# A change to a kernel

A Trainium2 kernel in raw Bass for eight cores. Each change is traced through the code before it is run; then its result is given, and at the end why.

## The inputs

From the reference program:

~~~python
D_MODEL = 1024
BATCH = 8
SEQ = 4096
DEPTH = 1
DEC_BATCH = 2
DEC_SEQ = 8192
GRID_W = 64
MIX_WIDTH = D_MODEL
ATTN_WIDTH = MIX_WIDTH // 2
FOURIER_WIDTH = MIX_WIDTH - ATTN_WIDTH
HEAD_DIM = 64
N_Q_HEADS = ATTN_WIDTH // HEAD_DIM
N_KV_HEADS = 2
GQA_GROUP = N_Q_HEADS // N_KV_HEADS
KV_WIDTH = N_KV_HEADS * HEAD_DIM
N_FOURIER_GROUPS = 4
FOURIER_GROUP_DIM = FOURIER_WIDTH // N_FOURIER_GROUPS
ROPE_THETA = 10000.0
Q_BLOCK = 128
EPS = 1e-6
SPLITS = [ATTN_WIDTH,
          ATTN_WIDTH + KV_WIDTH,
          ATTN_WIDTH + 2 * KV_WIDTH,
          2 * ATTN_WIDTH + 2 * KV_WIDTH,
          2 * ATTN_WIDTH + 2 * KV_WIDTH + FOURIER_WIDTH]
IN_WIDTH = 2 * ATTN_WIDTH + 2 * KV_WIDTH + 2 * FOURIER_WIDTH
def setup_inputs(seed: int = 0) -> dict:
    key = jax.random.key(seed)
    ks = jax.random.split(key, 10)
    f32 = jnp.float32
    x_prompt = jax.random.normal(ks[0], (BATCH, SEQ, D_MODEL), f32)
    x_sample = jax.random.normal(ks[1], (DEC_BATCH, DEC_SEQ, D_MODEL), f32)
    ln_w = 1.0 + 0.02 * jax.random.normal(ks[2], (DEPTH, D_MODEL), f32)
    w_in = jax.random.normal(ks[3], (DEPTH, D_MODEL, IN_WIDTH), f32) * D_MODEL ** -0.5
    q_norm = 1.0 + 0.02 * jax.random.normal(ks[4], (DEPTH, HEAD_DIM), f32)
    k_norm = 1.0 + 0.02 * jax.random.normal(ks[5], (DEPTH, HEAD_DIM), f32)
    w_fourier = jax.random.normal(ks[6], (DEPTH, N_FOURIER_GROUPS, FOURIER_GROUP_DIM, FOURIER_GROUP_DIM), f32) * FOURIER_GROUP_DIM ** -0.5
    b_fourier = 0.02 * jax.random.normal(ks[7], (DEPTH, N_FOURIER_GROUPS, FOURIER_GROUP_DIM), f32)
    w_out = jax.random.normal(ks[8], (DEPTH, MIX_WIDTH, D_MODEL), f32) * MIX_WIDTH ** -0.5
    final_norm = 1.0 + 0.02 * jax.random.normal(ks[9], (D_MODEL,), f32)
    return {"x_prompt": x_prompt, "x_sample": x_sample, "ln_w": ln_w, "w_in": w_in,
            "q_norm": q_norm, "k_norm": k_norm, "w_fourier": w_fourier, "b_fourier": b_fourier,
            "w_out": w_out, "final_norm": final_norm}
~~~

## The kernel

This version passes the check below. Parts that the changes do not touch are left out, as marked.

~~~python
import contextlib
import numpy as np
import ml_dtypes
import concourse.bass as bass
import concourse.mybir as mybir
from concourse.bass_utils import run_bass_kernel_spmd
F32 = mybir.dt.float32
BF16 = mybir.dt.bfloat16
AF = mybir.ActivationFunctionType
ALU = mybir.AluOpType
AX = mybir.AxisListType
bf = ml_dtypes.bfloat16
D = 1024
INW = 2304
EPS = 1e-6
N_CORES = 8
def rope_tab(tok):
    tok = np.asarray(tok)
    row = (tok // 64).astype(np.float32)
    col = (tok % 64).astype(np.float32)
    inv = (np.float32(10000.0) ** (-np.arange(0, 32, 2, dtype=np.float32) / np.float32(32))).astype(np.float32)
    ang = np.concatenate([row[..., None] * inv, col[..., None] * inv], axis=-1).astype(np.float32)
    return np.concatenate([np.cos(ang), np.sin(ang)], axis=-1).astype(np.float32)
def pair(J, c):
    return (0, J // 2) if c == 0 else (c, J - c)
def chunk_cols(J, c):
    a, b = pair(J, c)
    n = 128 // J
    if c:
        return [(a + m * J, ri) for m in range(n) for ri in (0, 1)]
    cols = [(0, 0), (64, 0)]
    for k in [m * J for m in range(1, n)] + [b + m * J for m in range(n)]:
        if k < 64:
            cols += [(k, 0), (k, 1)]
    return cols
def stage1_cols(J, chunks):
    p = np.arange(128)
    out = []
    for c in chunks:
        for k1, ri in chunk_cols(J, c):
            a = 2 * np.pi * p * k1 / 128.0
            out.append(-np.sin(a) if ri else np.cos(a))
    return np.stack(out, 1) / np.sqrt(128.0)
def stage2_mat(J, c, tiles):
    S = 128 * J
# ... lines 46 to 67 left out
def cs_mats():
    c = np.arange(128)
    a = 2 * np.pi * np.outer(c, c) / 128.0
    return (np.cos(a) / np.sqrt(128.0)).astype(np.float32), (np.sin(a) / np.sqrt(128.0)).astype(np.float32)
NP, NS, NT, NOWN = 32, 64, 96, 48
NC_P, NCH = 16, 24
def is_p(T):
    return T < NP
def nkt(C):
    return NP if C < NC_P else NS
SIZES = (2, 2)
S_BASE = (0, SIZES[0])
ACC = sum(SIZES)
BG = list(range(ACC + 2, 8))
UNITS = [(C, hp, kt) for C in range(NCH) for hp in range(4) for kt in range(nkt(C))]
GROUPS = []
# ... lines 84 to 88 left out
NG = len(GROUPS)
GROUP_OF = {u: i for i, g in enumerate(GROUPS) for u in g}
UNIT_NO = {u: n for n, u in enumerate(UNITS)}
PARTS = {"tr": 2, "kv": 4, "u": 8, "q": 8, "ga": 8, "gf": 8, "out": 8}
COST = {"tr": 225, "kv": 218, "u": 216, "y1": 216, "kt": 110, "q": 216, "qt": 220, "ga": 216, "gf": 218,
        "fx": 432, "fo": 436, "yt": 220, "out": 216}
def parts(*x):
    return [x + (n,) for n in range(PARTS[x[0]])]
def last_part(x):
    return x[-1] == PARTS[x[0]] - 1
def pass1(lo, hi):
    first = [("st", lo), ("st", lo + 1), ("h", lo), ("st", lo + 2), ("h", lo + 1)] + parts("tr", lo)
    its = []
    for T in range(lo, hi):
        it = []
        if T % 2 == 0:
            it.append(("rk", T // 2))
        if T + 3 < hi:
            it.append(("st", T + 3))
        if T + 2 < hi:
            it.append(("h", T + 2))
        if T + 1 < hi:
            it += parts("tr", T + 1)
        it += parts("kv", T) + parts("u", T)
        K = T // 2
        if T % 2 and T - lo >= 3:
            it.append(("kt", K - 1))
        if T > lo:
            it.append(("y1", T - 1))
        if T % 2:
            it.append(("kq", K))
        elif T > lo:
            it.append(("kn", K - 1))
        its.append(it)
    K = (hi - 1) // 2
    last = [("y1", hi - 1), ("kn", K), ("kt", K)]
    return first, its, last
def window(C):
    B, N = 2 * (C - 1), 2 * (C + 1)
    prev, nxt = C > 0, C + 1 < NCH
    out = []
    def add(cond, *es):
        if cond:
            out.extend(es)
    if C == 0:
        out += [("wc", 16), ("wc", 17), ("wc", 18), ("wc", 19)] + parts("ga", 0) + parts("ga", 1)
    add(nxt, ("rq", N), ("rq", N + 1))
    add(True, ("yl", C))
    add(prev, ("yt", B))
    add(True, *parts("gf", C, 0))
    add(prev, ("yt", B + 1))
    add(True, *parts("gf", C, 1))
    add(nxt, ("hl", C + 1))
    add(True, ("fx", C, 0))
    add(prev, *parts("out", B, 0))
    add(True, ("fx", C, 1))
    add(prev, *parts("out", B, 1))
    add(True, ("fo", C, 0))
    add(prev, ("os", B))
    add(nxt, *parts("q", N))
    add(True, ("fx", C, 2))
    add(prev, ("of", B), *parts("out", B + 1, 0))
    add(nxt, ("qn", N))
    add(True, ("fx", C, 3))
    add(prev, *parts("out", B + 1, 1))
    add(True, ("fo", C, 1))
    add(prev, ("os", B + 1))
    add(nxt, *parts("q", N + 1), *parts("ga", N), ("qt", N))
    add(prev, ("of", B + 1))
    add(nxt, ("qn", N + 1), *parts("ga", N + 1), ("qt", N + 1))
    if C == 0:
        k = 20
        late = []
        for i, x in enumerate(out):
            late.append(x)
            if i > 24 and k < 28 and (x[0] not in PARTS or last_part(x)):
                late.append(("wc", k))
                k += 1
        out = late
        assert k == 28
    return out
def tail(C):
    B = 2 * C
    return ([("yt", B), ("yt", B + 1)] + parts("out", B, 0) + parts("out", B, 1) + [("os", B)]
            + parts("out", B + 1, 0) + [("of", B)] + parts("out", B + 1, 1) + [("os", B + 1), ("of", B + 1)])
def cost(x):
    return COST.get(x[0], 0)
def merge(main, side):
    def frac(xs):
        tot = float(sum(cost(x) for x in xs)) or 1.0
        c, out = 0.0, []
        for x in xs:
            more = x[0] in PARTS and x[-1] > 0
            out.append((out[-1][0] if more else c / tot, x))
            c += cost(x)
        return out
    both = [(f, 0, n, x) for n, (f, x) in enumerate(frac(main))] + [(f, 1, n, x) for n, (f, x) in enumerate(frac(side))]
    both.sort()
    return [x for _, _, _, x in both]
def make_plan():
    plan = []
    first, its, last = pass1(0, NP)
    plan += first[:3] + [("wc", k) for k in range(8)] + first[3:]
    for T, it in enumerate(its):
        plan += it
        if 16 <= T < 24:
            plan.append(("wc", 8 + T - 16))
        if T == 2:
            plan.append(("hl", 0))
        if T == 20:
            plan += [("rq", 0), ("rq", 1)]
        if T == 26:
            plan += parts("q", 0)
        if T == 27:
            plan += parts("q", 1) + [("qn", 0)]
        if T == 28:
            plan += [("qn", 1)]
        if T == 30:
            plan += [("qt", 0), ("qt", 1)]
    plan += last
    side_first, side_its, side_last = pass1(NP, NT)
    side = side_first + [x for it in side_its for x in it] + side_last
    total = float(sum(cost(x) for x in side))
    sides = [[] for _ in range(NC_P)]
    c, w = 0.0, 0
    for x in side:
        if not (x[0] in PARTS and x[-1] > 0):
            w = min(NC_P - 1, int(c / total * (NC_P - 0.2)))
        sides[w].append(x)
        c += cost(x)
    bg = []
    for C in range(NCH):
        m = merge(window(C), sides[C]) if C < NC_P else window(C)
        lo, hi = GROUP_OF[C, 0, 0], GROUP_OF[C, 3, nkt(C) - 1]
        tot = float(sum(cost(x) for x in m))
        c, span = 0.0, hi - lo - 6
        at = {}
        for x in m:
            at.setdefault(lo + 3 + int(c / tot * span), []).append(x)
            c += cost(x)
        bg.append(at)
    for i in range(NG):
        plan.append(("A", i))
        for at in bg:
            plan += at.get(i, [])
    plan += tail(NCH - 1)
    return plan
def place_loads(plan, slots):
    first, last = {}, {}
    for n, x in enumerate(plan):
        if x[0] == "st":
            first["x", x[1]] = n
        elif x[0] == "h":
            last["x", x[1]] = n
        elif x[0] == "wc":
            first["w", x[1]] = last["w", x[1]] = n
        elif x[:1] == ("out",) and x[2:] == (0, 0):
            first["r", x[1]] = n
        elif x[0] == "of":
            last["r", x[1]] = n
    free = [(-1, s) for s in range(slots)]
    holder = [None] * slots
    at, slot, before = {}, {}, {}
    for key in sorted(first, key=lambda k: first[k]):
        free.sort()
        pos, s = free.pop(0)
        assert pos < first[key], (key, pos, first[key])
        at.setdefault(pos, []).append(key)
        slot[key], before[key] = s, holder[s]
        holder[s] = key
        free.append((last[key], s))
    out = [("xl", k) for k in at.get(-1, [])]
    for n, x in enumerate(plan):
        out.append(x)
        out += [("xl", k) for k in at.get(n, [])]
    return out, slot, before
NX = 4
PLAN, XSLOT, XBEFORE = place_loads(make_plan(), NX)
XVAL, STORED = {}, {}
# ... lines 268 to 277 left out
BANK, BEFORE, LAST_USE = {}, {}, {}
_n, _banks = 0, list(range(8))
for _x in PLAN:
    if _x[0] == "A" and len(_banks) == 8:
        PRE_USE = dict(LAST_USE)
# ... lines 283 to 286 left out
    elif _x[0] in PARTS and _x[-1] == 0:
        _key = _x[:-1]
    if _key is not None:
        BANK[_key] = _banks[_n % len(_banks)]
# ... lines 291 to 293 left out
GATE = {}
# ... lines 295 to 297 left out
def freed(use):
# ... lines 299 to 308 left out
        return "kT", use[1] + 1
    if k == "q":
        return "qx", use[1] + 1
    if k == "qt":
        return "qT", use[1] + 1
    if k in ("ga", "gf"):
        return "gs", GATE[use] + 1
    if k == "fx":
        return "xT", 4 * use[1] + use[2] + 1
    if k == "fo":
        return "fo", 2 * (2 * use[1] + use[2]) + 2
    if k == "yt":
        return "yTa", use[1] + 1
    return "ra", 2 * use[1] + use[2] + 1
def build():
    nc = bass.Bass("TRN2", target_bir_lowering=False)
    def din(name, shape, dt=F32):
        return nc.dram_tensor(name, list(shape), dt, kind="ExternalInput").ap()
# ... lines 327 to 340 left out
    yp_d = nc.dram_tensor("yp", [NP, 128, D], F32, kind="ExternalOutput").ap()
    yo_d = nc.dram_tensor("yo", [16, 128, D], F32, kind="ExternalOutput").ap()
    hts = nc.dram_tensor("hts", [NOWN, 128, D], BF16, kind="Internal").ap()
    ysp = nc.dram_tensor("ysp", [128, NP, 512], BF16, kind="Internal").ap()
    yss = nc.dram_tensor("yss", [32, NS, 512], BF16, kind="Internal").ap()
    st = contextlib.ExitStack()
    ARENA_BYTES = 207 * 1024
    arena = st.enter_context(nc.sbuf_tensor("arena", [128, ARENA_BYTES // 4], F32))
    psum = st.enter_context(nc.psum_tensor("psum", [128, 4096], F32))
    off = [0]
    def get(shape, dt):
        n = int(np.prod(shape))
        size = (n * (4 if dt == F32 else 2) + 31) // 32 * 32
        a = arena[:, off[0] // 4:(off[0] + size) // 4]
        off[0] += size
        assert off[0] <= ARENA_BYTES, off[0]
        if dt != F32:
            a = a.bitcast(dt)
        a = a[:, 0:n]
        if len(shape) == 2:
            a = a.rearrange("p (a b) -> p a b", b=shape[1])
        elif len(shape) == 3:
            a = a.rearrange("p (a b c) -> p a b c", b=shape[1], c=shape[2])
        return a
    names = ("consts_in ident_ones ident nh vones qc_mm qc wc st sq1 ms rs h trm hT kvm kx vx um ue ym ye "
             "ksq kss kms krs kn kr ktm kT qzero qm qx qsq qss qms qrs qn qr qtm qT gam th gs gfm fxm xT fom fo "
             "qk ex pv rc y ytm yTa om ra bn osq oss oms ors yo").split()
    S = {n: st.enter_context(nc.semaphore(n)) for n in names}
    for n, k in (("x_in", NX), ("stored", NX), ("hs", 3), ("hl", 1), ("rk_in", 2), ("rq_in", 2), ("yw", 2), ("yl", 2)):
        for i in range(k):
            S[n, i] = st.enter_context(nc.semaphore("%s%d" % (n, i)))
    ident = get((128,), BF16)
# ... lines 373 to 385 left out
    kT = {0: get((NP * 128,), BF16), 1: get((NS * 128,), BF16)}
    vx = {0: get((NP, 2, 65), BF16), 1: get((NS, 2, 65), BF16)}
    xb = [get((D,), F32) for _ in range(NX)]
    hb = [get((D,), BF16) for _ in range(2)]
    hT = [get((8, 128), BF16) for _ in range(3)]
    stt_ = [get((16,), F32) for _ in range(4)]
    kxf = [get((256,), F32) for _ in range(2)]
    ksq = get((256,), F32)
# ... lines 394 to 401 left out
    qsq = get((512,), F32)
    qta, qtb = get((256,), F32), get((256,), F32)
    qb = [get((512,), BF16) for _ in range(2)]
    qst = [get((24,), F32) for _ in range(2)]
    rqt = [get((64,), F32) for _ in range(2)]
    qT = [get((4, 512), BF16) for _ in range(2)]
    sga = [get((2, 512), BF16) for _ in range(2)]
    sgf = get((4, 256), BF16)
    th = get((512,), F32)
    pT = [get((512 * max(SIZES),), BF16) for _ in range(3)]
    yb2 = get((2, 512), BF16)
    yTa = get((4, 256), BF16)
    yTf = [get((4, 256), BF16) for _ in range(2)]
    mtb = [get((2, 512), BF16) for _ in range(2)]
    y1b = [get((2, 512), BF16) for _ in range(2)]
    xT = [get((512,), BF16) for _ in range(4)]
    rcp = get((4,), F32)
    ost = [get((16,), F32) for _ in range(2)]
    cc_t, sc_t = qsq[:, 0:128], qsq[:, 128:256]
    wf_t = qxf[0].rearrange("p (g d) -> p g d", g=4)
    def bank(i, n=1):
        return psum[:, 512 * i:512 * (i + n)]
    def acc(H, t, ab):
        return bank(ACC + H % 2)[:, (t * 2 + ab) * 65:(t * 2 + ab + 1) * 65]
    def job(T):
        return 0 if T < NP else 1
    def x_tile(T):
        return xp_d[T] if T < NP else xs_d[T - NP]
    CONSTS = 16 * 11
    def pe(e):
        def free(key):
            b = BEFORE[key]
            if b is not None:
                e.wait_ge(S[freed(b)[0]], freed(b)[1])
            return bank(BANK[key])
        def use(x):
            return free(x[:-1]) if x[-1] == 0 else bank(BANK[x[:-1]])
        def scores(i):
# ... lines 440 to 446 left out
            for n, (C, hp, kt) in enumerate(g):
                jb = 0 if C < NC_P else 1
                if hp == 0 and kt == 0:
                    e.wait_ge(S["qT"], 2 * C + 2)
                    e.wait_ge(S["kT"], (NP if jb == 0 else NT) // 2)
                ins = e.matmul(bank(S_BASE[i % 2] + n), kT[jb][:, kt * 128:(kt + 1) * 128], qT[C % 2][:, hp, :], start=True, stop=True)
            ins.then_inc(S["qk"], 1)
        def values(i):
            g = GROUPS[i]
            e.wait_ge(S["ex"], i + 1)
            for n, (C, hp, kt) in enumerate(g):
                jb = 0 if C < NC_P else 1
                H = 4 * C + hp
                if kt == 0:
                    if H >= 2:
                        e.wait_ge(S["y"], H - 1)
                    if hp == 0:
                        e.wait_ge(S["vx"], NP if jb == 0 else NT)
                    if H < 2 and PRE_USE.get(ACC + H) is not None:
                        e.wait_ge(S[freed(PRE_USE[ACC + H])[0]], freed(PRE_USE[ACC + H])[1])
# ... lines 467 to 479 left out
        for x in PLAN:
# ... lines 481 to 511 left out
            elif k == "y1":
                T = x[1]
# ... lines 514 to 519 left out
            elif k == "kt":
                K = x[1]
# ... lines 522 to 535 left out
            elif k == "qt":
                A = x[1]
# ... lines 538 to 579 left out
            elif k == "yt":
                B = x[1]
# ... lines 582 to 598 left out
    def act(e):
        for x in PLAN:
            k = x[0]
            if k == "A":
# ... lines 603 to 607 left out
                elif i == 0:
                    e.wait_ge(S["st"], NP)
                e.activation(pT[i % 3][:, 0:512 * len(g)], bank(S_BASE[i % 2], len(g)), AF.Exp, scale=0.125).then_inc(S["ex"], 1)
            elif k == "st" and x[1] < NP:
                T = x[1]
                e.wait_ge(S["x_in", XSLOT["x", T]], XVAL["x", T])
                if T >= 1:
                    e.wait_ge(S["st"], T)
                if T >= 4:
                    e.wait_ge(S["rs"], T - 3)
                e.activation(pT[0][:, 0:1024], xb[XSLOT["x", T]], AF.Square, accum_out=stt_[T % 4][:, 0:1]).then_inc(S["st"], 1)
            elif k == "kv" and last_part(x) and x[1] < NP:
                T = x[1]
                K = T // 2
                ps = bank(BANK[x[:2]])
                e.wait_ge(S["kvm"], T + 1)
                if K >= 2:
                    e.wait_ge(S["kr"], 6 * (K - 1))
                e.activation(kxf[K % 2][:, (T % 2) * 128:(T % 2 + 1) * 128], ps[:, 0:128], AF.Copy).then_inc(S["kx"], 1)
                e.activation(vx[0][:, T, :, 0:64], ps[:, 128:256].rearrange("p (a d) -> p a d", a=2), AF.Copy).then_inc(S["vx"], 1)
            elif k == "u" and last_part(x) and x[1] < NP:
                T = x[1]
                e.wait_ge(S["um"], T + 1)
                if T >= 2:
                    e.wait_ge(S["ym"], T - 1)
                e.activation(ub[T % 2], bank(BANK[x[:2]]), AF.Copy).then_inc(S["ue"], 1)
            elif k == "y1" and x[1] < NP:
                T = x[1]
                e.wait_ge(S["ym"], T + 1)
                if T >= 2:
                    e.wait_ge(S["yw", T % 2], 16 * (T // 2))
                e.activation(yb[T % 2], bank(BANK[x]), AF.Copy).then_inc(S["ye"], 1)
            elif k == "ga" and last_part(x):
                A = x[1]
                n = GATE[x[:2]]
                e.wait_ge(S["gam"], A + 1)
                if n >= 1:
                    e.wait_ge(S["gs"], n)
                e.activation(th, bank(BANK[x[:2]]), AF.Tanh, scale=0.5).then_inc(S["th"], 1)
            elif k == "gf" and last_part(x):
                C, f = x[1:3]
                n = GATE[x[:3]]
                e.wait_ge(S["gfm"], 2 * C + f + 1)
                if n >= 1:
                    e.wait_ge(S["gs"], n)
                e.activation(th, bank(BANK[x[:3]]), AF.Tanh, scale=0.5).then_inc(S["th"], 1)
    def dve(e):
        e.wait_ge(S["consts_in"], CONSTS)
        for g in range(4):
            for ri in range(2):
                e.wait_ge(S["qc_mm"], g * 2 + ri + 1)
                e.tensor_copy(qc[:, g, ri, :], bank(g * 2 + ri)[:, 0:128]).then_inc(S["qc"], 1)
        def finalize(C, hp):
            H = 4 * C + hp
# ... lines 662 to 667 left out
            if hp == 0:
                e.wait_ge(S["gs"], GATE["ga", 2 * C + 1] + 1)
                if C:
                    e.wait_ge(S["ytm"], 2 * C)
# ... lines 672 to 677 left out
        for x in PLAN:
# ... lines 679 to 683 left out
            elif k == "wc":
                w = x[1]
                src = xb[XSLOT["w", w]]
                e.wait_ge(S["x_in", XSLOT["w", w]], XVAL["w", w])
                if w < 8:
                    e.tensor_scalar(wkv[:, w, :], src[:, 0:256], lnw_col[:, w:w + 1], None, ALU.mult)
                    e.tensor_scalar(wu[:, w, :], src[:, 256:768], lnw_col[:, w:w + 1], None, ALU.mult).then_inc(S["wc"], 1)
                elif w < 16:
                    kc = w - 8
                    o = wqa[:, kc, 0:512].rearrange("p (hp ab d) -> p hp ab d", hp=4, ab=2)
                    i = src[:, 0:512].rearrange("p (ab hp d) -> p hp ab d", hp=4, ab=2)
                    e.tensor_scalar(o, i, lnw_col[:, kc:kc + 1], None, ALU.mult)
                    e.tensor_scalar(wqa[:, kc, 512:1024], src[:, 512:1024], lnw_col[:, kc:kc + 1], None, ALU.mult).then_inc(S["wc"], 1)
                elif w < 20:
                    kc = 2 * (w - 16)
                    e.tensor_scalar(wgf[:, kc, :], src[:, 0:512], lnw_col[:, kc:kc + 1], None, ALU.mult)
                    e.tensor_scalar(wgf[:, kc + 1, :], src[:, 512:1024], lnw_col[:, kc + 1:kc + 2], None, ALU.mult).then_inc(S["wc"], 1)
                else:
                    e.tensor_scalar(wo[:, w - 20, :], src, 0.5, None, ALU.mult).then_inc(S["wc"], 1)
            elif k == "st" and x[1] >= NP:
                T = x[1]
                n = T - NP
                s, xt = stt_[T % 4], xb[XSLOT["x", T]]
                e.wait_ge(S["x_in", XSLOT["x", T]], XVAL["x", T])
                e.wait_ge(S["rs"], T - 3)
                e.bn_stats(s[:, 4:10], xt[:, 0:512]).then_inc(S["bn"], 1)
                e.bn_stats(s[:, 10:16], xt[:, 512:1024]).then_inc(S["bn"], 1)
                e.wait_ge(S["bn"], 3 * n + 2)
                e.bn_aggr(s[:, 2:4], s[:, 4:16]).then_inc(S["bn"], 1)
                e.wait_ge(S["bn"], 3 * n + 3)
                e.scalar_tensor_tensor(s[:, 0:1], s[:, 2:3], s[:, 2:3], s[:, 3:4], ALU.mult, ALU.add).then_inc(S["st"], 1)
            elif k == "h":
                T = x[1]
                e.wait_ge(S["rs"], T + 1)
                if T >= 2:
                    e.wait_ge(S["trm"], T - 1)
                e.tensor_scalar(hb[T % 2], xb[XSLOT["x", T]], stt_[T % 4][:, 1:2], None, ALU.mult).then_inc(S["h"], 1)
            elif k == "tr" and last_part(x):
                T = x[1]
                e.wait_ge(S["trm"], T + 1)
                if T >= 3:
                    e.wait_ge(S["um"], T - 2)
                    if T - 3 < NOWN:
                        e.wait_ge(S["hs", T % 3], 16 * ((T - 3) // 3 + 1))
                e.tensor_copy(hT[T % 3].rearrange("p a b -> p (a b)"), bank(BANK[x[:2]]).bitcast(BF16)).then_inc(S["hT"], 1)
            elif k == "kv" and last_part(x) and x[1] >= NP:
                T = x[1]
                K = T // 2
                ps = bank(BANK[x[:2]])
                e.wait_ge(S["kvm"], T + 1)
                e.wait_ge(S["kr"], 6 * (K - 1))
                e.tensor_copy(kxf[K % 2][:, (T % 2) * 128:(T % 2 + 1) * 128], ps[:, 0:128]).then_inc(S["kx"], 1)
                e.tensor_copy(vx[1][:, T - NP, :, 0:64], ps[:, 128:256].rearrange("p (a d) -> p a d", a=2)).then_inc(S["vx"], 1)
            elif k == "kq":
                K = x[1]
                e.wait_ge(S["kx"], 2 * K + 2)
                if K:
                    e.wait_ge(S["kss"], K)
                if K >= 2:
                    e.wait_ge(S["krs"], K - 1)
                e.tensor_tensor(ksq, kxf[K % 2], kxf[K % 2], ALU.mult).then_inc(S["ksq"], 1)
                e.wait_ge(S["ksq"], K + 1)
                e.tensor_reduce(kst[K % 2][:, 0:4], ksq.rearrange("p (h d) -> p h d", d=64), AX.X, ALU.add).then_inc(S["kss"], 1)
            elif k == "kn":
                K = x[1]
                e.wait_ge(S["krs"], K + 1)
                for n in range(4):
                    hd = kxf[K % 2][:, n * 64:(n + 1) * 64]
                    ins = e.scalar_tensor_tensor(hd, hd, kst[K % 2][:, 8 + n:9 + n], gk, ALU.mult, ALU.mult)
                ins.then_inc(S["kn"], 1)
            elif k == "kt":
                K = x[1]
                jb = job(2 * K)
                c0 = (2 * K - (0 if jb == 0 else NP)) * 128
                e.wait_ge(S["ktm"], K + 1)
                e.tensor_copy(kT[jb][:, c0:c0 + 256], bank(BANK[x]).bitcast(BF16)[:, 0:256]).then_inc(S["kT"], 1)
            elif k == "u" and last_part(x) and x[1] >= NP:
                T = x[1]
                e.wait_ge(S["um"], T + 1)
                e.wait_ge(S["ym"], T - 1)
                e.tensor_copy(ub[T % 2], bank(BANK[x[:2]])).then_inc(S["ue"], 1)
            elif k == "y1" and x[1] >= NP:
                T = x[1]
                e.wait_ge(S["ym"], T + 1)
                e.wait_ge(S["yw", T % 2], 16 * (T // 2))
                e.tensor_copy(yb[T % 2][0:32, :], bank(BANK[x])[0:32, :]).then_inc(S["ye"], 1)
            elif k == "q" and last_part(x):
                A = x[1]
                e.wait_ge(S["qm"], A + 1)
                if A >= 2:
                    e.wait_ge(S["qr"], 6 * (A - 1))
                e.tensor_copy(qxf[A % 2], bank(BANK[x[:2]])).then_inc(S["qx"], 1)
                e.wait_ge(S["qx"], A + 1)
                if A:
                    e.wait_ge(S["qss"], A)
                e.tensor_tensor(qsq, qxf[A % 2], qxf[A % 2], ALU.mult).then_inc(S["qsq"], 1)
                e.wait_ge(S["qsq"], A + 1)
                if A >= 2:
                    e.wait_ge(S["qrs"], A - 1)
                e.tensor_reduce(qst[A % 2][:, 0:8], qsq.rearrange("p (h d) -> p h d", d=64), AX.X, ALU.add).then_inc(S["qss"], 1)
            elif k == "qn":
                A = x[1]
                e.wait_ge(S["qrs"], A + 1)
                for n in range(8):
                    hd = qxf[A % 2][:, n * 64:(n + 1) * 64]
                    ins = e.scalar_tensor_tensor(hd, hd, qst[A % 2][:, 16 + n:17 + n], gq, ALU.mult, ALU.mult)
                ins.then_inc(S["qn"], 1)
            elif k == "qt":
                A = x[1]
                C, t = A // 2, A % 2
                e.wait_ge(S["qtm"], A + 1)
                if A == 0:
                    e.wait_ge(S["qzero"], 2)
                if C >= 2 and t == 0:
                    e.wait_ge(S["qk"], GROUP_OF[C - 2, 3, nkt(C - 2) - 1] + 1)
                ps = bank(BANK[x]).bitcast(BF16)[:, 0:512].rearrange("p (h k) -> p h k", h=4)
                e.tensor_copy(qT[C % 2][0:64, :, t * 128:(t + 1) * 128], ps[0:64])
                e.tensor_copy(qT[C % 2][64:128, :, 256 + t * 128:256 + (t + 1) * 128], ps[64:128]).then_inc(S["qT"], 1)
            elif k == "ga" and last_part(x):
                A = x[1]
                C, t = A // 2, A % 2
                e.wait_ge(S["th"], GATE[x[:2]] + 1)
                if C >= 2 and t == 0:
                    e.wait_ge(S["y"], 4 * (C - 1))
                e.scalar_tensor_tensor(sga[C % 2][:, t, :], th, 1.0, bank(BANK[x[:2]]), ALU.add, ALU.mult).then_inc(S["gs"], 1)
            elif k == "gf" and last_part(x):
                C, f = x[1:3]
                e.wait_ge(S["th"], GATE[x[:3]] + 1)
                if C:
                    e.wait_ge(S["fo"], 2 * (2 * (C - 1) + f) + 2)
                e.scalar_tensor_tensor(sgf[:, 2 * f:2 * f + 2, :].rearrange("p a b -> p (a b)"), th, 1.0, bank(BANK[x[:3]]),
                                       ALU.add, ALU.mult).then_inc(S["gs"], 1)
            elif k == "fx":
                C, g = x[1:]
                e.wait_ge(S["fxm"], 4 * C + g + 1)
                if C:
                    e.wait_ge(S["fom"], 2 * (C - 1) + g // 2 + 1)
                e.tensor_copy(xT[g], bank(BANK[x])).then_inc(S["xT"], 1)
            elif k == "fo":
                C, f = x[1:]
                e.wait_ge(S["fom"], 2 * C + f + 1)
                e.wait_ge(S["gs"], GATE["gf", C, f] + 1)
                if C >= 2 and f == 0:
                    e.wait_ge(S["om"], 4 * (C - 1))
                for gg in range(2):
                    g = 2 * f + gg
                    e.scalar_tensor_tensor(yTf[C % 2][:, g, :], bank(BANK[x])[:, gg * 256:(gg + 1) * 256], bfc[:, g:g + 1],
                                           sgf[:, g, :], ALU.add, ALU.mult).then_inc(S["fo"], 1)
            elif k == "yt":
                B = x[1]
# ... lines 834 to 837 left out
                e.tensor_copy(yTa[:, :, t * 128:(t + 1) * 128],
                              bank(BANK[x]).bitcast(BF16)[:, 0:512].rearrange("p (c k) -> p c k", c=4)).then_inc(S["yTa"], 1)
            elif k == "out" and last_part(x):
                B, half = x[1:3]
                xt = xb[XSLOT["r", B]][:, half * 512:(half + 1) * 512]
                e.wait_ge(S["x_in", XSLOT["r", B]], XVAL["r", B])
                e.wait_ge(S["om"], 2 * B + half + 1)
                e.tensor_tensor(xt, bank(BANK[x[:3]]), xt, ALU.add).then_inc(S["ra"], 1)
            elif k == "os":
                B = x[1]
                s, xt = ost[B % 2], xb[XSLOT["r", B]]
                e.wait_ge(S["ra"], 2 * B + 2)
                if B >= 2:
                    e.wait_ge(S["yo"], B - 1)
                e.bn_stats(s[:, 4:10], xt[:, 0:512]).then_inc(S["osq"], 1)
                e.bn_stats(s[:, 10:16], xt[:, 512:1024]).then_inc(S["osq"], 1)
                e.wait_ge(S["osq"], 3 * B + 2)
                e.bn_aggr(s[:, 2:4], s[:, 4:16]).then_inc(S["osq"], 1)
                e.wait_ge(S["osq"], 3 * B + 3)
                e.scalar_tensor_tensor(s[:, 0:1], s[:, 2:3], s[:, 2:3], s[:, 3:4], ALU.mult, ALU.add).then_inc(S["oss"], 1)
            elif k == "of":
                B = x[1]
# ... lines 860 to 862 left out
    def rope(e, name, n, xf, ta, tb, out, cosb, sinb, t, heads):
        if n:
            e.wait_ge(S[name], 6 * n)
        x4 = xf.rearrange("p (t h i two) -> p t h i two", t=t, h=heads, two=2)
        o4 = out.rearrange("p (t h i two) -> p t h i two", t=t, h=heads, two=2)
        cosb = cosb.unsqueeze(2).to_broadcast([128, t, heads, 32])
        sinb = sinb.unsqueeze(2).to_broadcast([128, t, heads, 32])
        ta4 = ta.rearrange("p (t h i) -> p t h i", t=t, h=heads)
        tb4 = tb.rearrange("p (t h i) -> p t h i", t=t, h=heads)
        x1, x2 = x4[:, :, :, :, 0], x4[:, :, :, :, 1]
        e.tensor_tensor(ta4, x1, cosb, ALU.mult).then_inc(S[name], 1)
        e.tensor_tensor(tb4, x2, sinb, ALU.mult).then_inc(S[name], 1)
        e.wait_ge(S[name], 6 * n + 2)
        e.tensor_tensor(o4[:, :, :, :, 0], ta4, tb4, ALU.subtract).then_inc(S[name], 1)
        e.wait_ge(S[name], 6 * n + 3)
        e.tensor_tensor(ta4, x1, sinb, ALU.mult).then_inc(S[name], 1)
        e.tensor_tensor(tb4, x2, cosb, ALU.mult).then_inc(S[name], 1)
        e.wait_ge(S[name], 6 * n + 5)
        e.tensor_tensor(o4[:, :, :, :, 1], ta4, tb4, ALU.add).then_inc(S[name], 1)
    def pool(e):
# ... lines 883 to 890 left out
        for b in range(2):
            e.memset(qT[b], 0.0).then_inc(S["qzero"], 1)
        for x in PLAN:
            k = x[0]
            if k == "st":
                T = x[1]
                s = stt_[T % 4]
                e.wait_ge(S["st"], T + 1)
                if T >= 4:
                    e.wait_ge(S["h"], T - 3)
                e.tensor_scalar(s[:, 2:3], s[:, 0:1], 1.0 / D if T < NP else 1.0, EPS, ALU.mult, ALU.add).then_inc(S["ms"], 1)
                e.wait_ge(S["ms"], T + 1)
                e.tensor_tensor(s[:, 1:2], s[:, 2:3], nhalf[:, 0:1], ALU.pow).then_inc(S["rs"], 1)
            elif k == "kq":
                K = x[1]
                s = kst[K % 2]
                e.wait_ge(S["kss"], K + 1)
                e.tensor_scalar(s[:, 4:8], s[:, 0:4], 1.0 / 64, EPS, ALU.mult, ALU.add).then_inc(S["kms"], 1)
                e.wait_ge(S["kms"], K + 1)
                e.tensor_tensor(s[:, 8:12], s[:, 4:8], nhalf[:, 0:4], ALU.pow).then_inc(S["krs"], 1)
            elif k == "kn":
                K = x[1]
                tab = rkt[K % 2]
                e.wait_ge(S["kn"], K + 1)
                e.wait_ge(S["rk_in", K % 2], 16 * (K // 2 + 1))
                if K >= 2:
                    e.wait_ge(S["ktm"], K - 1)
                rope(e, "kr", K, kxf[K % 2], kta, ktb, kb[K % 2], tab[:, :, 0:32], tab[:, :, 32:64], 2, 2)
            elif k == "q" and last_part(x):
                A = x[1]
                s = qst[A % 2]
                e.wait_ge(S["qss"], A + 1)
                e.tensor_scalar(s[:, 8:16], s[:, 0:8], 1.0 / 64, EPS, ALU.mult, ALU.add).then_inc(S["qms"], 1)
                e.wait_ge(S["qms"], A + 1)
                e.tensor_tensor(s[:, 16:24], s[:, 8:16], nhalf, ALU.pow).then_inc(S["qrs"], 1)
            elif k == "qn":
                A = x[1]
                tab = rqt[A % 2].unsqueeze(1)
                e.wait_ge(S["qn"], A + 1)
                e.wait_ge(S["rq_in", A % 2], 16 * (A // 2 + 1))
                if A >= 2:
                    e.wait_ge(S["qtm"], A - 1)
                rope(e, "qr", A, qxf[A % 2], qta, qtb, qb[A % 2], tab[:, :, 0:32], tab[:, :, 32:64], 1, 8)
            elif k == "os":
                B = x[1]
                s = ost[B % 2]
                e.wait_ge(S["oss"], B + 1)
                e.tensor_scalar(s[:, 2:3], s[:, 0:1], 1.0, EPS, ALU.mult, ALU.add).then_inc(S["oms"], 1)
                e.wait_ge(S["oms"], B + 1)
                e.tensor_tensor(s[:, 1:2], s[:, 2:3], nhalf[:, 0:1], ALU.pow).then_inc(S["ors"], 1)
    def sp(e):
# ... lines 942 to 944 left out
        e.dma_start(out=wf_t[:, 2:4, :], in_=w_f[2:4].rearrange("g c d -> c g d")).then_inc(S["consts_in"], 16)
        e.dma_start(out=lnw_col, in_=ln_w.rearrange("(k p) -> p k", p=128), allow_slow_non_contiguous=True).then_inc(S["consts_in"], 16)
        e.dma_start(out=gq, in_=q_norm.partition_broadcast(128)).then_inc(S["consts_in"], 16)
        e.dma_start(out=gk, in_=k_norm.partition_broadcast(128)).then_inc(S["consts_in"], 16)
        e.dma_start(out=bfc, in_=b_f.rearrange("g d -> d g"), allow_slow_non_contiguous=True).then_inc(S["consts_in"], 16)
        e.dma_start(out=fn_bc, in_=fnorm.partition_broadcast(128)).then_inc(S["consts_in"], 16)
        e.wait_ge(S["consts_in"], CONSTS - 16)
        e.dma_start(out=bfc, in_=b_f.rearrange("g d -> d g"), allow_slow_non_contiguous=True).then_inc(S["consts_in"], 16)
        for x in PLAN:
            k = x[0]
            if k == "xl":
# ... lines 956 to 958 left out
                if b is not None:
                    if b[0] == "x":
                        e.wait_ge(S["h"], b[1] + 1)
                    elif b[0] == "w":
                        e.wait_ge(S["wc"], b[1] + 1)
                    else:
                        e.wait_ge(S["stored", slot], STORED[b])
# ... lines 966 to 986 left out
            elif k == "tr" and last_part(x) and x[1] < NOWN:
                T = x[1]
                e.wait_ge(S["hT"], T + 1)
                e.dma_start(out=hts[T], in_=hT[T % 3].rearrange("p a b -> p (a b)")).then_inc(S["hs", T % 3], 16)
            elif k == "hl":
                C = x[1]
# ... lines 993 to 999 left out
            elif k == "rk":
                K = x[1]
# ... lines 1002 to 1004 left out
            elif k == "rq":
                A = x[1]
# ... lines 1007 to 1009 left out
            elif k == "y1":
                T = x[1]
# ... lines 1012 to 1016 left out
            elif k == "yl":
                C = x[1]
# ... lines 1019 to 1027 left out
            elif k == "of":
                B = x[1]
# ... lines 1030 to 1044 left out
_NC = None
_CONST = None
def own_chunks(qr):
    return list(range(8 * qr, 8 * qr + 8))
def tile_order(J, chunks):
    own = [j for c in chunks for j in pair(J, c)]
    return own + [j for j in range(J) if j not in own]
def _consts():
# ... lines 1053 to 1057 left out
    def pairs(tiles, J):
        t = np.stack([rope_tab(J * p + j) for j in tiles])
        return t.reshape(len(tiles) // 2, 2, 128, 64).transpose(0, 2, 1, 3)
# ... lines 1061 to 1065 left out
    for qr in range(4):
# ... lines 1067 to 1073 left out
    _CONST = c
    return c
def kernel(x_prompt, x_sample, ln_w, w_in, q_norm, k_norm, w_fourier, b_fourier, w_out, final_norm):
    global _NC
    if _NC is None:
        _NC = build()
# ... lines 1080 to 1097 left out
        b, qr = core // 4, core % 4
# ... lines 1099 to 1107 left out
        b, qr = core // 4, core % 4
# ... lines 1109 to 1112 left out
~~~

## The check

Each version is built for the chip and then run in the instruction-level simulator with its race detector on. The run must end, and the outputs must be finite and agree with the reference within bounds. A version can fail by a data race, a semaphore race, a deadlock, NaN or inf, wrong values, a read of memory that it has not written, or a refusal by the build. The simulator fills memory that was never written with NaN and refuses most reads of bytes that still belong to an earlier tile.

## Change 1, to the kernel above

~~~diff
--- before.py
+++ after.py
@@ -97,28 +97,32 @@
 def last_part(x):
     return x[-1] == PARTS[x[0]] - 1
 def pass1(lo, hi):
-    first = [("st", lo), ("st", lo + 1), ("h", lo), ("st", lo + 2), ("h", lo + 1)] + parts("tr", lo)
+    first = [("sa", lo), ("st", lo), ("sa", lo + 1), ("st", lo + 1), ("h", lo), ("sa", lo + 2), ("st", lo + 2), ("h", lo + 1)] + parts("tr", lo)
     its = []
     for T in range(lo, hi):
+        K = T // 2
         it = []
         if T % 2 == 0:
-            it.append(("rk", T // 2))
+            it.append(("rk", K))
+        if T + 1 < hi:
+            it += parts("tr", T + 1)
+        if T % 2 == 0 and T > lo:
+            it.append(("kn", K - 1))
+        it += parts("kv", T)
+        if T + 3 < hi:
+            it.append(("sa", T + 3))
+        it += parts("u", T)[:4]
         if T + 3 < hi:
             it.append(("st", T + 3))
+        it += parts("u", T)[4:]
         if T + 2 < hi:
             it.append(("h", T + 2))
-        if T + 1 < hi:
-            it += parts("tr", T + 1)
-        it += parts("kv", T) + parts("u", T)
-        K = T // 2
         if T % 2 and T - lo >= 3:
             it.append(("kt", K - 1))
         if T > lo:
             it.append(("y1", T - 1))
         if T % 2:
             it.append(("kq", K))
-        elif T > lo:
-            it.append(("kn", K - 1))
         its.append(it)
     K = (hi - 1) // 2
     last = [("y1", hi - 1), ("kn", K), ("kt", K)]
@@ -131,37 +135,44 @@
         if cond:
             out.extend(es)
     if C == 0:
-        out += [("wc", 16), ("wc", 17), ("wc", 18), ("wc", 19)] + parts("ga", 0) + parts("ga", 1)
+        out += ([("wc", 16), ("wc", 17)] + parts("ga", 0) + [("wc", 18), ("tg", "ga", 0), ("wc", 19)] + parts("ga", 1)
+                + [("eg", "ga", 0), ("tg", "ga", 1)])
     add(nxt, ("rq", N), ("rq", N + 1))
     add(True, ("yl", C))
     add(prev, ("yt", B))
     add(True, *parts("gf", C, 0))
+    add(C == 0, ("eg", "ga", 1))
     add(prev, ("yt", B + 1))
-    add(True, *parts("gf", C, 1))
+    add(True, ("tg", "gf", C, 0), *parts("gf", C, 1))
     add(nxt, ("hl", C + 1))
-    add(True, ("fx", C, 0))
+    add(True, ("fx", C, 0), ("eg", "gf", C, 0), ("tg", "gf", C, 1))
     add(prev, *parts("out", B, 0))
-    add(True, ("fx", C, 1))
+    add(True, ("fx", C, 1), ("eg", "gf", C, 1))
+    add(nxt, *parts("q", N))
     add(prev, *parts("out", B, 1))
+    add(nxt, ("qq", N))
     add(True, ("fo", C, 0))
     add(prev, ("os", B))
-    add(nxt, *parts("q", N))
+    add(nxt, *parts("q", N + 1))
     add(True, ("fx", C, 2))
-    add(prev, ("of", B), *parts("out", B + 1, 0))
     add(nxt, ("qn", N))
+    add(prev, *parts("out", B + 1, 0), ("of", B))
+    add(nxt, ("qq", N + 1))
     add(True, ("fx", C, 3))
+    add(nxt, *parts("ga", N))
     add(prev, *parts("out", B + 1, 1))
+    add(nxt, ("tg", "ga", N), ("qn", N + 1))
     add(True, ("fo", C, 1))
     add(prev, ("os", B + 1))
-    add(nxt, *parts("q", N + 1), *parts("ga", N), ("qt", N))
+    add(nxt, ("qt", N), *parts("ga", N + 1), ("eg", "ga", N), ("tg", "ga", N + 1))
     add(prev, ("of", B + 1))
-    add(nxt, ("qn", N + 1), *parts("ga", N + 1), ("qt", N + 1))
+    add(nxt, ("qt", N + 1), ("eg", "ga", N + 1))
     if C == 0:
         k = 20
         late = []
         for i, x in enumerate(out):
             late.append(x)
-            if i > 24 and k < 28 and (x[0] not in PARTS or last_part(x)):
+            if i > 30 and k < 28 and (x[0] not in PARTS or last_part(x)):
                 late.append(("wc", k))
                 k += 1
         out = late
@@ -188,7 +199,7 @@
 def make_plan():
     plan = []
     first, its, last = pass1(0, NP)
-    plan += first[:3] + [("wc", k) for k in range(8)] + first[3:]
+    plan += first[:5] + [("wc", k) for k in range(8)] + first[5:]
     for T, it in enumerate(its):
         plan += it
         if 16 <= T < 24:
@@ -200,10 +211,12 @@
         if T == 26:
             plan += parts("q", 0)
         if T == 27:
-            plan += parts("q", 1) + [("qn", 0)]
+            plan += [("qq", 0)] + parts("q", 1)
         if T == 28:
+            plan += [("qn", 0), ("qq", 1)]
+        if T == 29:
             plan += [("qn", 1)]
-        if T == 30:
+        if T == 31:
             plan += [("qt", 0), ("qt", 1)]
     plan += last
     side_first, side_its, side_last = pass1(NP, NT)
@@ -236,7 +249,7 @@
 def place_loads(plan, slots):
     first, last = {}, {}
     for n, x in enumerate(plan):
-        if x[0] == "st":
+        if x[0] == "sa":
             first["x", x[1]] = n
         elif x[0] == "h":
             last["x", x[1]] = n
@@ -312,7 +325,7 @@
     if k == "qt":
         return "qT", use[1] + 1
     if k in ("ga", "gf"):
-        return "gs", GATE[use] + 1
+        return "gc", GATE[use] + 1
     if k == "fx":
         return "xT", 4 * use[1] + use[2] + 1
     if k == "fo":
@@ -363,7 +376,7 @@
             a = a.rearrange("p (a b c) -> p a b c", b=shape[1], c=shape[2])
         return a
     names = ("consts_in ident_ones ident nh vones qc_mm qc wc st sq1 ms rs h trm hT kvm kx vx um ue ym ye "
-             "ksq kss kms krs kn kr ktm kT qzero qm qx qsq qss qms qrs qn qr qtm qT gam th gs gfm fxm xT fom fo "
+             "ksq kss kms krs kn kr ktm kT qzero qm qx qsq qss qms qrs qn qr qtm qT gam gc th gs gfm fxm xT fom fo "
              "qk ex pv rc y ytm yTa om ra bn osq oss oms ors yo").split()
     S = {n: st.enter_context(nc.semaphore(n)) for n in names}
     for n, k in (("x_in", NX), ("stored", NX), ("hs", 3), ("hl", 1), ("rk_in", 2), ("rq_in", 2), ("yw", 2), ("yl", 2)):
@@ -407,6 +420,7 @@
     qT = [get((4, 512), BF16) for _ in range(2)]
     sga = [get((2, 512), BF16) for _ in range(2)]
     sgf = get((4, 256), BF16)
+    gb = [get((512,), F32) for _ in range(2)]
     th = get((512,), F32)
     pT = [get((512 * max(SIZES),), BF16) for _ in range(3)]
     yb2 = get((2, 512), BF16)
@@ -419,6 +433,7 @@
     ost = [get((16,), F32) for _ in range(2)]
     cc_t, sc_t = qsq[:, 0:128], qsq[:, 128:256]
     wf_t = qxf[0].rearrange("p (g d) -> p g d", g=4)
+    print(off[0], ARENA_BYTES)
     def bank(i, n=1):
         return psum[:, 512 * i:512 * (i + n)]
     def acc(H, t, ab):
@@ -637,20 +652,12 @@
                 if T >= 2:
                     e.wait_ge(S["yw", T % 2], 16 * (T // 2))
                 e.activation(yb[T % 2], bank(BANK[x]), AF.Copy).then_inc(S["ye"], 1)
-            elif k == "ga" and last_part(x):
-                A = x[1]
-                n = GATE[x[:2]]
-                e.wait_ge(S["gam"], A + 1)
+            elif k == "tg":
+                n = GATE[x[1:]]
+                e.wait_ge(S["gc"], n + 1)
                 if n >= 1:
                     e.wait_ge(S["gs"], n)
-                e.activation(th, bank(BANK[x[:2]]), AF.Tanh, scale=0.5).then_inc(S["th"], 1)
-            elif k == "gf" and last_part(x):
-                C, f = x[1:3]
-                n = GATE[x[:3]]
-                e.wait_ge(S["gfm"], 2 * C + f + 1)
-                if n >= 1:
-                    e.wait_ge(S["gs"], n)
-                e.activation(th, bank(BANK[x[:3]]), AF.Tanh, scale=0.5).then_inc(S["th"], 1)
+                e.activation(th, gb[n % 2], AF.Tanh, scale=0.5).then_inc(S["th"], 1)
     def dve(e):
         e.wait_ge(S["consts_in"], CONSTS)
         for g in range(4):
@@ -700,14 +707,16 @@
                     e.tensor_scalar(wgf[:, kc + 1, :], src[:, 512:1024], lnw_col[:, kc + 1:kc + 2], None, ALU.mult).then_inc(S["wc"], 1)
                 else:
                     e.tensor_scalar(wo[:, w - 20, :], src, 0.5, None, ALU.mult).then_inc(S["wc"], 1)
-            elif k == "st" and x[1] >= NP:
-                T = x[1]
-                n = T - NP
-                s, xt = stt_[T % 4], xb[XSLOT["x", T]]
+            elif k == "sa" and x[1] >= NP:
+                T = x[1]
                 e.wait_ge(S["x_in", XSLOT["x", T]], XVAL["x", T])
                 e.wait_ge(S["rs"], T - 3)
-                e.bn_stats(s[:, 4:10], xt[:, 0:512]).then_inc(S["bn"], 1)
-                e.bn_stats(s[:, 10:16], xt[:, 512:1024]).then_inc(S["bn"], 1)
+                e.bn_stats(stt_[T % 4][:, 4:10], xb[XSLOT["x", T]][:, 0:512]).then_inc(S["bn"], 1)
+            elif k == "st" and x[1] >= NP:
+                T = x[1]
+                n = T - NP
+                s = stt_[T % 4]
+                e.bn_stats(s[:, 10:16], xb[XSLOT["x", T]][:, 512:1024]).then_inc(S["bn"], 1)
                 e.wait_ge(S["bn"], 3 * n + 2)
                 e.bn_aggr(s[:, 2:4], s[:, 4:16]).then_inc(S["bn"], 1)
                 e.wait_ge(S["bn"], 3 * n + 3)
@@ -773,6 +782,8 @@
                 if A >= 2:
                     e.wait_ge(S["qr"], 6 * (A - 1))
                 e.tensor_copy(qxf[A % 2], bank(BANK[x[:2]])).then_inc(S["qx"], 1)
+            elif k == "qq":
+                A = x[1]
                 e.wait_ge(S["qx"], A + 1)
                 if A:
                     e.wait_ge(S["qss"], A)
@@ -799,20 +810,29 @@
                 ps = bank(BANK[x]).bitcast(BF16)[:, 0:512].rearrange("p (h k) -> p h k", h=4)
                 e.tensor_copy(qT[C % 2][0:64, :, t * 128:(t + 1) * 128], ps[0:64])
                 e.tensor_copy(qT[C % 2][64:128, :, 256 + t * 128:256 + (t + 1) * 128], ps[64:128]).then_inc(S["qT"], 1)
-            elif k == "ga" and last_part(x):
-                A = x[1]
-                C, t = A // 2, A % 2
-                e.wait_ge(S["th"], GATE[x[:2]] + 1)
-                if C >= 2 and t == 0:
-                    e.wait_ge(S["y"], 4 * (C - 1))
-                e.scalar_tensor_tensor(sga[C % 2][:, t, :], th, 1.0, bank(BANK[x[:2]]), ALU.add, ALU.mult).then_inc(S["gs"], 1)
-            elif k == "gf" and last_part(x):
-                C, f = x[1:3]
-                e.wait_ge(S["th"], GATE[x[:3]] + 1)
-                if C:
-                    e.wait_ge(S["fo"], 2 * (2 * (C - 1) + f) + 2)
-                e.scalar_tensor_tensor(sgf[:, 2 * f:2 * f + 2, :].rearrange("p a b -> p (a b)"), th, 1.0, bank(BANK[x[:3]]),
-                                       ALU.add, ALU.mult).then_inc(S["gs"], 1)
+            elif k in ("ga", "gf") and last_part(x):
+                n = GATE[x[:-1]]
+                if k == "ga":
+                    e.wait_ge(S["gam"], x[1] + 1)
+                else:
+                    e.wait_ge(S["gfm"], 2 * x[1] + x[2] + 1)
+                if n >= 2:
+                    e.wait_ge(S["gs"], n - 1)
+                e.tensor_copy(gb[n % 2], bank(BANK[x[:-1]])).then_inc(S["gc"], 1)
+            elif k == "eg":
+                n = GATE[x[1:]]
+                e.wait_ge(S["th"], n + 1)
+                if x[1] == "ga":
+                    C, t = x[2] // 2, x[2] % 2
+                    dst = sga[C % 2][:, t, :]
+                    if C >= 2 and t == 0:
+                        e.wait_ge(S["y"], 4 * (C - 1))
+                else:
+                    C, f = x[2:]
+                    dst = sgf[:, 2 * f:2 * f + 2, :].rearrange("p a b -> p (a b)")
+                    if C:
+                        e.wait_ge(S["fo"], 2 * (2 * (C - 1) + f) + 2)
+                e.scalar_tensor_tensor(dst, th, 1.0, gb[n % 2], ALU.add, ALU.mult).then_inc(S["gs"], 1)
             elif k == "fx":
                 C, g = x[1:]
                 e.wait_ge(S["fxm"], 4 * C + g + 1)
@@ -916,7 +936,7 @@
                 if K >= 2:
                     e.wait_ge(S["ktm"], K - 1)
                 rope(e, "kr", K, kxf[K % 2], kta, ktb, kb[K % 2], tab[:, :, 0:32], tab[:, :, 32:64], 2, 2)
-            elif k == "q" and last_part(x):
+            elif k == "qq":
                 A = x[1]
                 s = qst[A % 2]
                 e.wait_ge(S["qss"], A + 1)
~~~

### Trace

1. The diff, hunk by hunk.
 - `pass1`: new item `sa`; `st`, `h`, `kn`, `tr` move; `parts("u", T)` is cut into `[:4]` and `[4:]` with `st` between.
 - `window`: new items `tg`, `eg`, `qq`; `q`, `ga`, `out`, `of`, `qt` reordered.
 - `make_plan`: `first[:5]`, `qq` items, `qn`/`qt` of the first two q tiles later.
 - `place_loads`: first use of an x slot is now `sa`.
 - `freed`: banks of `ga`/`gf` are released by `gc`.
 - `names`: semaphore `gc`. Buffers: `gb`, 2 x 2048 bytes, and a `print`.
 - `act`: tanh reads `gb` at `tg`. `dve`: `bn_stats` split over `sa`/`st`; `q` split into copy and `qq`; gate copy into `gb`; gate product at `eg`. `pool`: q statistics at `qq`.

2. Space: `gb` adds 4096 bytes per partition. `get` asserts `off[0] <= ARENA_BYTES`, 211968. Lines 373-385 and 394-401 are left out, so the total cannot be formed exactly. The printed buffers, plus sizes implied by use (wkv 4096, wu 8192, wqa 16384, wgf 8192, wo 16384, fn_bc 4096 and small ones), come to roughly 209700 with `gb`. Nothing shows an overflow.

3. Gate chain. Can `gc`, `th`, `gs` lock? GATE numbers in C=0: ga0=0, ga1=1, gf(0,0)=2, gf(0,1)=3 (the lines building GATE are left out; order of plan is assumed by the old waits as well). The copy for n waits `gs >= n - 1`: for n=2, `gs>=1` comes from `("eg","ga",0)`, earlier on DVE. For n=3, `gs>=2` comes from `("eg","ga",1)`, placed right after gf(0,0). For n=4 (ga 2), eg of n=2 and n=3 precede it. For n=6 (gf(1,0)), `gs>=5` is met by eg of n=4, before the window's end. `tg` n waits `gc>=n+1` and `gs>=n`, and eg n-1 stands before it each time. `gb[n % 2]` is overwritten only after `gs >= n-1`, which means eg n-2 has read it; that eg waited on `th`, so tanh has read it too. `th` is protected by `gs >= n`.

4. Gate operands: the copy is PSUM to SBUF on VectorE, F32, and tanh reads SBUF. The final product has two SBUF tensor inputs, both starting at partition 0. The bank release by `gc` follows the only remaining PSUM read. No fault here.

5. Statistics split. `sa` T writes columns 4:10 after `rs >= T - 3`, and `st` T writes 10:16 with no such wait, but after `sa` on the same in-order queue. Counts: `bn` is 3n+1 after sa, 3n+2 after the second half, 3n+3 after aggregation. Does another sa come between sa T and st T? In `first` they alternate sa, st; in an iteration `sa T+3` is followed by `st T+3`. So the old counts 3n+2 and 3n+3 still mean the same increments. For T < NP ACT and Pool still work at `st`.

6. `qq`: DVE waits `qx >= A + 1`, then does the square and the reduce; Pool waits `qss >= A + 1`. In windows `qq N` precedes `qn N`; in pass 1, `qq 0` at T=27, `qn 0` at T=28, `qq 1` before `qn 1`, `qt` at T=31. The chain stays in order.

7. The cut of `u`. In the first pass `st` has no bank, so between u part 3 and part 4 of one tile PE meets no other bank key: harmless. The sample half is different, since it passes through `merge`. There
 `more = x[0] in PARTS and x[-1] > 0` and `out.append((out[-1][0] if more else c / tot, x))`
 keep parts contiguous by giving each the fraction of the item before it. For part 4 the item before is now `st`, whose fraction is `c / tot`, after four parts at 216. So u parts 0-3 and 4-7 carry different fractions. Question: do main items with bank keys fall between, and how many fit?

8. Banks available then: `SIZES = (2, 2)`, `ACC = 4`, `BG = list(range(6, 8))`, so two banks once the A items have begun; assignment is `_banks[_n % len(_banks)]`. The switch of `_banks` and the step of `_n` are in left-out lines, but that cyclic index with two banks means one other key between the halves takes the other bank, and a second takes u's own bank.

9. Window 0 by hand. Main costs: ga0 0-1728, ga1 to 3456, gf(0,0) to 5200, gf(0,1) to 6944, fx0 to 7376, fx1 to 7808, q2 to 9536, fo0 to 9972, q3 to 11700, fx2 to 12132, fx3 to 12564, ga2 to 14292, fo1 14292-14728, qt2 14728-14948, ga3 14948-16676, qt3 to 16896. Total 16896; `wc`, `eg`, `tg`, `qn` cost 0.
 Side: total over 64 tiles is 28800 + 55808 + 110592 + 13824 + 3520 = 212544. `int(c / total * 15.8)` keeps items starting below about 13452 in window 0. With tr 450, kv 872, u 1728, y1 216 and kt 110, the halves of u start at: T=32 1772/2636, T=33 4822/5686, T=34 8088/8952, T=35 11354/12218. The window ends with tr 37 at 13858.

10. Scaled to main costs by 16896/13858, the gaps are: T=32, 2160 to 3214, no key starts; T=33, 5879 to 6933, none (fx0 at 6944 just misses); T=34, 9861 to 10914, only q3 at 9972; T=35, 13843 to 14897, both fo1 at 14292 and qt2 at 14728.
 So the sorted order is u35 parts 0-3, fo1, qt2, st 38, u35 parts 4-7. For T=34 one foreign key takes the other bank, and u completes: survivable.

11. T=35: u35 takes bank b, fo1 the other, and `("qt", 2)` takes b again. PE executes `free(key)` at qt: `b = BEFORE[key]`, then `e.wait_ge(S[freed(b)[0]], freed(b)[1])`. The use before on that bank is `("u", 35)`. The branch of `freed` for u is left out; the evacuation of that bank is `e.tensor_copy(ub[T % 2], bank(BANK[x[:2]])).then_inc(S["ue"], 1)`, run only at `last_part(x)` after `e.wait_ge(S["um"], T + 1)`. The last part of u35 stands behind qt2 in PE's own program, so `um` cannot reach 36. PE waits on an evacuation that waits on PE. The A items placed between do not help, since they are on the same queue.

12. Does `make_plan` put the parts back together? `at.setdefault(lo + 3 + int(c / tot * span), [])` is monotone in the merged order, so it keeps it. The other windows offer more such gaps, for example `yt` and `gf` starting 220 apart, inside gaps of over 1000.

13. Loads: an x slot is now held from `sa` to `h`; at `sa T+3` only tile T+2 is still held, and the `r` tiles hold at most two. Four slots suffice, so the assert closes that place.

14. Weighing: the gate pipeline, statistics and q split hold. The cut of `u` breaks the contiguity that `merge` relied on, and with two background banks PE stops at qt2 in window 0 on every schedule, before any output from the later windows. The lines left out only name the semaphore; one that permitted reuse earlier would overwrite a half-formed sum instead. The forecast is a deadlock.

Verdict before the run: it deadlocks (chance of passing: 4 in 100).

### Result

The version deadlocked.

~~~text
DeadlockException: Deadlock detected!
simulate(): machine quiescent with 5 timeline(s) still parked — deadlock:
  Core 0: DVE waits for an instruction of its own.
  Core 0: DVE is stuck at I-39864 (EventSemaphore, just before kernel.py:682): gs (Sem144) is 0 and must be >= 2. DVE I-39873 (TensorScalarPtr, kernel.py:835) would add 1, but comes 9 instructions after this wait, on the same engine; 95 more instructions would add to it.
  Core 0: ACT is stuck at I-32889 (EventSemaphore, just before kernel.py:660): gs (Sem144) is 0 and must be >= 1. DVE I-39873 (TensorScalarPtr, kernel.py:835) would add 1, but comes 9 instructions after I-39864, where DVE is stuck; 95 more instructions would add to it.
  Core 0: SP is stuck at I-48154 (EventSemaphore, just before kernel.py:1006): h (Sem112) is 34 and must be >= 35. DVE I-39879 (TensorScalarPtr, kernel.py:729) would add 1, but comes 15 instructions after I-39864, where DVE is stuck; 61 more instructions would add to it.
  Core 0: PE is stuck at I-1472 (EventSemaphore, just before kernel.py:467): ex (Sem151) is 16 and must be >= 17. ACT I-32893 (Activation, kernel.py:625) would add 1, but comes 4 instructions after I-32889, where ACT is stuck; 2031 more instructions would add to it.
  Core 0: PL is stuck at I-46013 (EventSemaphore, just before kernel.py:921): st (Sem108) is 36 and must be >= 37. DVE I-39906 (TensorScalarPtr, kernel.py:723) would add 1, but comes 42 instructions after I-39864, where DVE is stuck; 59 more instructions would add to it.
~~~

## Trying a fix

The message has DVE waiting for `gs` 2, at 0. That value fits only `finalize(0, 0)`: `GATE["ga", 1] + 1`, likely run at A 15, when head 0 ends. `("eg", "ga", 0)` comes later on DVE; PE's `ex` 17, ACT, SP and Pool wait behind it. In `merge`, the parts of `ga` 1 keep fraction 1728/16896, but the zero-cost `eg` and `tg` after them get 3456/16896, behind `u` 32: about A 15. `("eg", "ga", 1)`, after `gf`, lands near A 21. The change took the gate products out of the `ga` item. A repair can bring both before A 15; changing the wait would read an unfinished `sga`. So `tg` and `eg` inherit the preceding fraction, and `eg` of `ga` 1 precedes `gf`. The cut of `u` (steps 10 and 11) is mended too.

~~~diff
--- before.py
+++ after.py
@@ -112,8 +112,7 @@
         if T + 3 < hi:
             it.append(("sa", T + 3))
-        it += parts("u", T)[:4]
+        it += parts("u", T)
         if T + 3 < hi:
             it.append(("st", T + 3))
-        it += parts("u", T)[4:]
         if T + 2 < hi:
             it.append(("h", T + 2))
@@ -137,10 +136,9 @@
     if C == 0:
         out += ([("wc", 16), ("wc", 17)] + parts("ga", 0) + [("wc", 18), ("tg", "ga", 0), ("wc", 19)] + parts("ga", 1)
-                + [("eg", "ga", 0), ("tg", "ga", 1)])
+                + [("eg", "ga", 0), ("tg", "ga", 1), ("eg", "ga", 1)])
     add(nxt, ("rq", N), ("rq", N + 1))
     add(True, ("yl", C))
     add(prev, ("yt", B))
     add(True, *parts("gf", C, 0))
-    add(C == 0, ("eg", "ga", 1))
     add(prev, ("yt", B + 1))
     add(True, ("tg", "gf", C, 0), *parts("gf", C, 1))
@@ -190,5 +188,5 @@
         c, out = 0.0, []
         for x in xs:
-            more = x[0] in PARTS and x[-1] > 0
+            more = x[0] in ("tg", "eg") or (x[0] in PARTS and x[-1] > 0)
             out.append((out[-1][0] if more else c / tot, x))
             c += cost(x)
~~~

Both gate products of chunk 0 now follow the last part of `ga` 1 at a cost near 5228 of 30754, which is A 12, where the old kernel had them. All eight parts of `u` stay together, with `st` behind them, so two background banks suffice. Space is unchanged. The risks are a load order that trips `place_loads`, or a later fault in lines left out that this deadlock hid; both look small. Chance of passing: 84 in 100.

The patched version passed the check.

The run confirms that both gate products now come early enough; the patched version was not run on a chip. The patch cures the fault. `eg` of `ga` 1 directly behind its `tg` gives up an overlap, and `st` behind all of `u` gives up the cut, which `merge` and the `sides` loop could have kept. The `u` hunk was not tested alone. "Fits only" is false: the copy for `gf` (0, 1) waits for `gs` 2 too; line 682 decides. "Where the old kernel had them" holds for `ga` 1 only: the old product of `ga` 0 came earlier, in the last part of `ga` 0. That `finalize` runs at A 15 is a guess at left-out lines.

## Why change 1 failed

An in-order engine cannot pass a wait whose count needs an increment that stands later in its own program; the code and the message show this. Before the change the product ran inside the last part of `ga`, and `merge` keeps parts together, so both increments stood at A 12 at the latest. The Trainium skill's PSUM page calls the VectorE queue strict FIFO, so a chip would hang too (not run).

The trace in hindsight. The outcome was reached by a wrong cause: the trace blamed the cut of `u`.

Step 3 asked whether `gc`, `th`, `gs` could lock and tested only the gate items' own waits. It missed `finalize`'s printed wait.

Step 14 is false twice. "The gate pipeline, statistics and q split hold": the gate pipeline does not. "PE stops at qt2 in window 0 on every schedule": PE stopped earlier, at `ex` 17.

The costs and positions of steps 9 and 10 recount correctly. The lock at u35 and qt2 likely stood behind this one (not run alone). The patched version lacks it, since `pass1` puts `st` behind all eight parts of `u`.

Step 2's sum was an estimate; the build fitted. Steps 8 and 11 leaned on left-out lines.

To carry over. When an increment moves to a later plan item, find every wait on that semaphore, including waits inside helpers such as `finalize`, and compare both places: in one program if they share an engine, else along the chain of waits that joins the engines.
